# A change to a kernel

A Trainium2 kernel in raw Bass. Each change is traced through the code before it is run; then its result is given, and at the end why.

## The inputs

From the reference program:

~~~python
D_MODEL = 1024
BATCH = 1
SEQ = 256
DEPTH = 2
N_HEADS = 16
HEAD_DIM = D_MODEL // N_HEADS
Q_BLOCK = 128
POOL_WINDOWS = (2, 4, 8, 16)
N_POOL_GROUPS = len(POOL_WINDOWS)
POOL_CH = D_MODEL // N_POOL_GROUPS
N_EXPERTS = 32
N_EXPERT_GROUPS = 4
EXPERTS_PER_GROUP = N_EXPERTS // N_EXPERT_GROUPS
TOPK_GROUPS = 1
TOP_K = 2
D_FF_EXPERT = D_MODEL // 2
EXPERT_BLOCK = 256
N_MIXERS = 2
N_ATTN = (DEPTH + 1) // 2
N_POOL = DEPTH // 2
RMS_EPS = 1e-6
N_EVEN = (DEPTH + 1) // 2
N_ODD = DEPTH // 2
M_WIDTH = D_MODEL // 2
M_HEADS = 4
M_HEAD_DIM = M_WIDTH // M_HEADS
M_CONV = 4
QKV_BLOCK = 4
M_CHUNK = 64
S_WIDTH = D_MODEL // 2
S_GROUP = 16
S_GROUPS = S_WIDTH // S_GROUP
S_STATE = 64
DT_MIN = 1e-3
DT_MAX = 1e-1
IN_EVEN = 2 * M_WIDTH + S_WIDTH
MIX_EVEN = M_WIDTH + S_WIDTH
H_EXPAND = 128
H_HEADS = D_MODEL // H_EXPAND
H_WIDTH = H_HEADS * H_EXPAND
H_CHUNK = 64
IN_ODD = 4 * H_WIDTH
D_FF = -(-8 * D_MODEL // (3 * 256)) * 256
EPS = 1e-6
_drawn_inputs = setup_inputs
def setup_inputs(seed=0):
    out = dict(first_inputs(seed))
    for name, value in second_inputs(seed + 1).items():
        if name != "x":
            out[name + "_2"] = value
    return out
def setup_inputs(seed=0):
    import zlib
    import numpy as np
    out = dict(_drawn_inputs(seed))
    spreads = {}
    factors = {'ab_conv_b_2': 4.808,
     'ab_a_re_2': 200.0,
     'ab_b_glu_2': 27.221,
     'c_lb_raw_2': 7.749,
     'ab_a_im_2': 31.6,
     'ab_log_dt_2': 34.472,
     'ab_b_re_2': 43.696,
     'ab_b_im_2': 43.944,
     'ab_c_re_2': 43.12,
     'ab_c_im_2': 44.504}
    for name, (base, spread) in spreads.items():
        noise = np.random.default_rng([zlib.crc32(name.encode()), seed]).standard_normal(out[name].shape)
        drawn = base * np.exp(spread * noise) if base else spread * noise
        out[name] = __import__('jax').numpy.asarray(drawn.astype(out[name].dtype))
    for name, factor in factors.items():
        out[name] = (out[name] * factor).astype(out[name].dtype)
    return out
~~~

## The kernel

This version passes the check below. Parts that the changes do not touch are left out, as marked.

~~~python
from contextlib import ExitStack
import numpy as np
import concourse.bass as bass
from concourse import mybir
ALU = mybir.AluOpType
ACT = mybir.ActivationFunctionType
F32 = mybir.dt.float32
I32 = mybir.dt.int32
U32 = mybir.dt.uint32
AX = mybir.AxisListType
P = 128
D = 1024
S = 256
TT = S // P
KD = D // P
# ... lines 16 to 29 left out
S_WIDTH, S_GROUPS, S_STATE, S_GROUP = 512, 32, 64, 16
# ... lines 31 to 71 left out
VECTORS = [
    ("ada_b", 96), ("norm_mix_g", 16), ("c", 8), ("c_g_gain_2", 8),
    ("norm_g_2", 64), ("ab_conv_w_2", 16), ("c_lb_raw_2", 16), ("ab_conv_b_2", 4),
# ... lines 75 to 84 left out
class WeightRing:
    def __init__(self, buffer, landed, used):
# ... lines 87 to 93 left out
        self.next = 0
# ... lines 95 to 105 left out
    def take(self, pe, key):
        n = self.next
        self.next += 1
        want, _, k, m = self.units[n]
        assert want == key, (want, key)
        pe.wait_ge(self.landed[self.slots[n]], self.landed_at[n])
        return self.view(n, k, m)
def columns(w, c0, n):
    return w[:, c0:c0 + n].rearrange("(k p) n -> p k n", p=P)
def build_program(nc, A, out):
    with ExitStack() as ctx:
# ... lines 117 to 124 left out
        hT = sb("hT", [P, KD, S])
# ... lines 126 to 131 left out
        ps = ctx.enter_context(nc.psum_tensor("ps", [P, 8, 512], F32))
# ... lines 133 to 146 left out
        def col(name, i, n=1):
            return cols[:, col_at[name] + i:col_at[name] + i + n]
# ... lines 149 to 151 left out
            def take(*shape, dt=F32):
                n = int(np.prod(shape))
                v = arena[:, at[0]:at[0] + n]
                at[0] += n
                assert at[0] <= limit, at
                if dt is not F32:
                    v = v.bitcast(dt)
                names = "abcd"[:len(shape)]
                return v.rearrange(f"p ({' '.join(names)}) -> p {' '.join(names)}",
                                   **dict(zip(names, shape))) if len(shape) > 1 else v
# ... lines 162 to 166 left out
        ring = WeightRing(ring_buffer, weights_landed, weights_used)
        chain = {}
        uses = {"norm": 0, "scaled norm": 0, "turned norm": 0, "normed residual": 0}
# ... lines 170 to 174 left out
        def run_stages(name, eng):
            for n, f in enumerate(programs[name]):
# ... lines 177 to 191 left out
        def keep_busy(pe, count, bank):
            for _ in range(count):
                pe.matmul(ps[:, bank, 0:S], const("upto"), consts[:, 0:S], start=True, stop=True, skip_group_check=True)
# ... lines 195 to 197 left out
        take = carve()
# ... lines 199 to 218 left out
        def start_act(act):
# ... lines 220 to 223 left out
            act.activation(col("c", 0, 8), col("c", 0, 8), ACT.Silu)
# ... lines 225 to 233 left out
        take = carve(TABLES, 17 * 1024)
# ... lines 235 to 237 left out
        take = carve(LOW, TABLES)
        cosT, sinT = take(S_PAIRS, S), take(S_PAIRS, S)
        take = carve(LOW)
        pool_row, pool_w, pool_gain = take(D), take(KD, 256), take(D)
        take = carve(14720)
        router, router_bias = take(KD, N_EXPERTS), take(N_EXPERTS)
        router_loaded = sem("router_loaded")
        def s5_parameters():
# ... lines 246 to 251 left out
            c_in = take(2, 4, S_STATE)
# ... lines 253 to 259 left out
            def s5_loads(pool):
# ... lines 261 to 266 left out
                for n, name in enumerate(("ab_b_re_2", "ab_b_im_2")):
                    pool.dma_start(b_in[:, n, :, :], A[name][0].rearrange("(r g) n p -> (g n) r p", g=2)).then_inc(s5_wide_loaded, 16)
                for n, name in enumerate(("ab_c_re_2", "ab_c_im_2")):
                    pool.dma_start(c_in[:, n, :, :], A[name][0].rearrange("(c g) p n -> (g p) c n", c=4)).then_inc(s5_wide_loaded, 16)
# ... lines 271 to 320 left out
            def s5_second(pool):
# ... lines 322 to 331 left out
                for n in range(2):
# ... lines 333 to 336 left out
                    for g in range(2):
                        ins = pool.tensor_scalar(wide[:, :, g, :], c_in[:, n], const("odd16")[:, g:g + 1], 1.0 - 2.0 * n,
# ... lines 339 to 360 left out
        def s5_tables(pool):
            v = chain["pool"]
            R = S_PAIRS
            half_tmp = hT.rearrange("p k s -> p (k s)").rearrange("p (q s) -> p q s", q=S_PAIRS)
# ... lines 365 to 389 left out
        take = carve()
# ... lines 391 to 393 left out
        def spread(dve):
            v = chain["dve"]
            v(dve.memset(spread_c, 0.0))
            dve.tensor_copy(spread_c[:, :, WIDE - 1], col("c", 0, 8)).then_inc(c_spread, 1)
# ... lines 398 to 425 left out
        def condition_finish(dve, count, layer, n0, n1):
# ... lines 427 to 431 left out
            v(dve.tensor_tensor(by_row(flat)[:, n0:n1, :],
                                ps[:, COND, 0:48].rearrange("p (j n) -> p n j", j=4)[:, 0:n1 - n0, :],
                                by_row(col("ada_b", 48 * layer, 48))[:, n0:n1, :], ALU.add))
# ... lines 435 to 437 left out
            if n0 == 0:
                ins = dve.scalar_tensor_tensor(out=gain[:, layer, 0, :], in0=mod[:, layer, 1, :], scalar=1.0,
                                               in1=col("norm_mix_g", 8 * layer, 8), op0=ALU.add, op1=ALU.mult)
# ... lines 441 to 456 left out
        norm_signals = [sem(f"norm_{n}") for n in ("summed", "meaned", "rooted", "scaled", "turned")]
        x_ready, h_act, h_dve, h_first = sem("x_ready"), sem("h_act"), sem("h_dve"), sem("h_first")
# ... lines 459 to 462 left out
        class norm_steps:
            def __init__(self, scale_cols=None, shift_cols=None, turn=True, by4=False, x_at=None, bank=4, scaled=True):
                self.scale_cols, self.shift_cols, self.by4, self.x_at, self.bank = scale_cols, shift_cols, by4, x_at, bank
                self.u, self.turns = TT * uses["norm"], 4 * uses["turned norm"]
                self.scaled = TT * uses["scaled norm"]
                uses["norm"] += 1
                uses["turned norm"] += turn
# ... lines 470 to 473 left out
            def turned_to(self, k, t):
                on_dve = k in self.BY_DVE
                at = (self.BY_DVE if on_dve else self.BY_ACT).index(k) * P
                return hT[:, k, t * P:(t + 1) * P], ps[:, self.bank + 2 * t + on_dve, at:at + P]
# ... lines 478 to 484 left out
            def act_out(self, act, t):
                act.wait_ge(norm_signals[4], self.turns + 2 * t + 1)
                for k in self.BY_ACT:
                    o, i = self.turned_to(k, t)
                    act.activation(o, i, ACT.Identity, scale=self.scale_cols[:, k:k + 1],
# ... lines 490 to 503 left out
            def dve_out(self, dve, t):
                dve.wait_ge(norm_signals[4], self.turns + 2 * t + 2)
                for k in self.BY_DVE:
                    o, i = self.turned_to(k, t)
                    c = self.scale_cols[:, k:k + 1]
# ... lines 509 to 524 left out
        def first_norm():
# ... lines 526 to 539 left out
            def act_(act):
# ... lines 541 to 547 left out
            def dve_(dve):
# ... lines 549 to 555 left out
            stage(pe_, act_, dve_)
        head_norm_signals = [sem("heads_meaned"), sem("heads_rooted")]
        log_sigmoid_signals = [sem("log_sigmoid_exp"), sem("log_sigmoid_ln")]
        def attention():
# ... lines 560 to 575 left out
            v_tok = take(TT, D)
# ... lines 577 to 591 left out
            def proj_pe(pe):
                for c in range(4):
                    w = ring.take(pe, ("attn_in", c))
                    for j in range(4):
                        n = 4 * c + j
                        bank_free(pe, n)
                        for k in range(KD):
                            ins = pe.matmul(ps[:, n % BANKS, 0:S], w[:, k, j * P:(j + 1) * P], hT[:, k, :],
# ... lines 600 to 605 left out
                for c in range(4, 6):
                    w = ring.take(pe, ("attn_in", c))
                    for t in range(TT):
                        n = 16 + 2 * (c - 4) + t
                        bank_free(pe, n)
                        for k in range(KD):
                            ins = pe.matmul(ps[:, n % BANKS, :], hT[:, k, t * P:(t + 1) * P], w[:, k, :],
# ... lines 613 to 619 left out
                for t in range(TT):
                    for k in range(KD):
                        ins = pe.matmul(ps[:, 20 % BANKS, t * 16:(t + 1) * 16], hT[:, k, t * P:(t + 1) * P], w[:, k, :],
# ... lines 623 to 625 left out
            def take_projection(eng, n, copy):
# ... lines 627 to 629 left out
                else:
                    c, t = divmod(n - 16, 2)
                    copy(v_tok[:, t, c * 512:(c + 1) * 512], ps[:, n % BANKS, :]).then_inc(p_taken, 1)
# ... lines 633 to 685 left out
            turned, copied, mixed, stored = sem("attn_turned"), sem("attn_copied"), sem("attn_mixed"), sem("attn_stored")
# ... lines 687 to 701 left out
            def weigh(pe, i):
# ... lines 703 to 710 left out
                ins.then_inc(turned, 1)
            def mix(pe, i):
# ... lines 713 to 716 left out
                for j in range(2):
                    h = 2 * pair + j
                    for kt in range(qt + 1):
                        m = j * (qt + 1) + kt
                        ins = pe.matmul(ps[64 * j:64 * j + 64, 6, 0:P], v_tok[:, kt, h * 64:(h + 1) * 64],
# ... lines 722 to 726 left out
            def heads_pe(pe):
# ... lines 728 to 740 left out
                for t in range(TT):
                    for c, w in enumerate(units):
# ... lines 743 to 750 left out
            def heads_act(act):
                for i in range(N):
# ... lines 753 to 755 left out
                    if i >= 2:
                        act.wait_ge(turned, i - 1)
# ... lines 758 to 760 left out
            def heads_dve(dve, after):
                v = chain["dve"]
                for i in range(N + 3):
# ... lines 764 to 782 left out
                    if 2 <= i < N + 2:
                        m = i - 2
                        n = 2 * (m // 8 + 1) * P
                        dve.wait_ge(turned, m + 1)
# ... lines 787 to 814 left out
        quad_signals = [sem("quad_" + n) for n in (
            "picked", "weighted", "w_turned", "w_copied", "g_ready", "u_ready", "silu_done", "prod_done", "gathered",
# ... lines 817 to 819 left out
        def experts(layer, lead):
            lead_pe, lead_act, lead_dve, lead_pool, x_at = lead
            norm = norm_steps(gain[:, layer, 1, :], mod[:, layer, 3, :], by4=True, x_at=x_at)
            turns = uses["turned norm"]
# ... lines 824 to 888 left out
            def route_pe(pe):
                pe.wait_ge(router_loaded, 32)
                wait_h(pe, turns)
                for r in range(2):
                    for g in range(4):
                        ins = pe.matmul(ps[32 * g:32 * g + 32, 0, 0:S], router[:, 4 * r + g, :], hT[:, 4 * r + g, :],
# ... lines 895 to 903 left out
                keep_busy(pe, 9 if layer else 2, 0)
# ... lines 905 to 1087 left out
            (picked, weighted, w_turned, w_copied, g_ready, u_ready, silu_done, prod_done, gathered, xa_taken, xb_taken,
# ... lines 1089 to 1116 left out
            def quads_pe(pe):
                pe.drain().then_inc(combined, 1)
                keep_busy(pe, 5, 0)
# ... lines 1120 to 1130 left out
                def up(i, u0, phase, tokens, bank, ready, freed=weights_used, one=None):
# ... lines 1132 to 1141 left out
                    if phase:
                        ins.then_inc(ready, 1)
# ... lines 1144 to 1151 left out
                def down(i, phase, tokens, banks, freed=weights_used, one=None):
                    halves = [w.rearrange("p (k n) -> p k n", k=2) for h in range(2) for w in unit(i, 8 + 2 * phase + h, freed or one or weights_used)]
                    for half, bank in enumerate(banks):
# ... lines 1155 to 1166 left out
                def combine(b, weights, values, opens=False, freed=weights_used):
                    if opens:
                        pe.wait_ge(gates_taken, rows[-1][0])
                    for half in range(2):
                        pe.wait_ge(y_taken, 2 * b + (2 * j0 + 3 + half))
                        for t in range(TT):
                            ins = pe.matmul(ps[:, 2 * half + t, :], weights[:, t, :], values[:, half * 512:(half + 1) * 512],
# ... lines 1174 to 1236 left out
                ring.next += UNITS * FIRST_QUADS
# ... lines 1238 to 1245 left out
            def quads_act(act):
# ... lines 1247 to 1255 left out
                def silu(b, to, bank):
                    act.wait_ge(g_ready, i0 + b + 1)
                    act.activation(to, ps[:, bank, :], ACT.Silu).then_inc(silu_done, 1)
                def quad(i, b, overflow=False):
                    silu(b, silu_g, BG)
                    take_half(b + 1, xgT)
                def wide_quad(b):
                    take_half(b + 1, xgT_b)
                    silu(b, silu_g, BG)
                    silu(b + 1, silu_b, BXA)
                    take_half(b + 2, xgT)
                silu(0, silu_g, BG)
# ... lines 1268 to 1270 left out
                each_quad(act, quad, ((silu_done, 1), (xb_taken, 1)))
            def quads_dve(dve):
# ... lines 1273 to 1278 left out
                def build(count, between=None):
                    for n, a in enumerate((part, part2)):
# ... lines 1281 to 1284 left out
                    for n, a in enumerate((part, part2)):
# ... lines 1286 to 1303 left out
                def multiply(b, gated, bank, to=prod):
                    dve.wait_ge(silu_done, i0 + b + 1)
# ... lines 1306 to 1350 left out
            def all_pe(pe):
                lead_pe(pe)
                norm.pe_turn(pe, 0)
                keep_busy(pe, 6, norm.bank + 2)
                norm.pe_turn(pe, 1)
                keep_busy(pe, 3, 0)
# ... lines 1357 to 1372 left out
            def all_pool(pool):
# ... lines 1374 to 1377 left out
                if layer:
                    pool.wait_ge(combined, j0 + 1 + WIDE_QUAD + 2)
                    pool.dma_start(gates[:, 0, :], A["norm_final_g"].partition_broadcast(P)).then_inc(final_gain_loaded, 16)
                    for n, name in enumerate(("ab_wq_2", "ab_wk_2", "ab_wv_2")):
# ... lines 1382 to 1404 left out
        def pooling():
            norm = norm_steps(turn=False, x_at=new_x())
            scale_cols = gain[:, 1, 0, :]
            x_at = new_x()
            def channel(k):
                return hT[:, k, :], ps[:, 4 + k // 2, (k % 2) * S:(k % 2 + 1) * S], scale_cols[:, k:k + 1]
            def pe_(pe):
                keep_busy(pe, 10, 4)
# ... lines 1413 to 1423 left out
                for t in range(TT):
                    for g in range(4):
                        pe.wait_ge(*((pooled_act, 2 * (g // 2) + 2) if g % 2 else (pooled_dve, 2 * (g // 2) + 2)))
                        for k in range(2):
                            ins = pe.matmul(ps[:, 2 * (g // 2) + t, (g % 2) * 256:(g % 2 + 1) * 256],
                                            hT[:, 2 * g + k, t * P:(t + 1) * P], pool_w[:, 2 * g + k, :],
                                            start=(k == 0), stop=(k == 1))
                    ins.then_inc(pool_y, 1)
            def act_(act):
# ... lines 1433 to 1440 left out
            def dve_(dve, after):
# ... lines 1442 to 1455 left out
            return pe_, act_, dve_, None, x_at
        def final_norm():
            last = norm_steps(turn=False, x_at=new_x(), scaled=False)
            norm = norm_steps(col("norm_g_2", 0, 8), x_at=new_x())
            def pe_(pe):
                keep_busy(pe, 16, norm.bank)
                for t in range(TT):
                    norm.pe_turn(pe, t)
            def act_(act):
                for t in range(TT):
                    last.act_square(act, t)
                for t in range(TT):
                    last.act_root(act, t)
                for t in range(TT):
                    norm.act_square(act, t)
                    norm.act_root(act, t)
                for t in range(TT):
                    norm.act_out(act, t)
            def dve_(dve):
                add_from_psum(dve)
                dve.wait_ge(final_gain_loaded, 16)
                for t in range(TT):
                    last.dve_root(dve, t)
                    dve.scalar_tensor_tensor(out=x[:, t, :], in0=x[:, t, :], scalar=last.column(3, t), in1=gates[:, 0, :],
                                             op0=ALU.mult, op1=ALU.mult).then_inc(x_ready, 1)
                norm.dve_scale(dve, 0)
                norm.dve_scale(dve, 1)
                for t in range(TT):
                    norm.dve_out(dve, t)
            stage(pe_, act_, dve_)
        residual_signals = [sem(f"residual_{n}") for n in (
# ... lines 1487 to 1493 stand in the diff
            base = 4 * n
            ssq, ms, rt, rstd = small[:, 52:56], small[:, 56:58], small[:, 58:60], small[:, 60:62]
            u = TT * n
            if scale_cols is not None:
                turns = uses["turned norm"]
                uses["turned norm"] += 1
            halves = [slice(512 * half, 512 * half + 512) for half in range(2)]
            each = 1 if scale_cols is None else 2
# ... lines 1502 to 1509 stand in the diff
                    ins = act.activation(xn[:, t, halves[half]], ps[:, 2 * half + t, :], ACT.Square,
                                         accum_out=ssq[:, 2 * half + t:2 * half + t + 1])
                ins.then_inc(summed, 1)
                act.wait_ge(meaned, at(t))
                act.activation(rt[:, t:t + 1], ms[:, t:t + 1], ACT.Sqrt).then_inc(rooted, 1)
                if scale_cols is None:
                    return
                act.wait_ge(x_ready, x_at + t)
                act.activation(xn[:, t, :], x[:, t, :], ACT.Square, accum_out=ssq[:, t:t + 1]).then_inc(summed, 1)
                act.wait_ge(meaned, at(t) + 1)
                act.activation(rt[:, t:t + 1], ms[:, t:t + 1], ACT.Sqrt).then_inc(rooted, 1)
                for k in (2, 3, 6, 7):
                    act.wait_ge(turned, 2 * (u + t) + k // 4 + 1)
                    o, i = turned_to(k, t)
                    act.activation(o, i, ACT.Identity, scale=scale_cols[:, k:k + 1]).then_inc(h_act if t else h_first, 1)
            def dve_tile(dve, t):
                v = chain["dve"]
                dve.wait_ge(summed, at(t))
                m, r = ms[:, t:t + 1], rstd[:, t:t + 1]
                v(dve.tensor_tensor(m, ssq[:, t:t + 1], ssq[:, 2 + t:3 + t], ALU.add))
                dve.tensor_scalar(m, m, 1.0 / D, EPS, ALU.mult, ALU.add).then_inc(meaned, 1)
                dve.wait_ge(rooted, at(t))
                v(dve.reciprocal(r, rt[:, t:t + 1]))
                if t == 0:
                    dve.wait_ge(gain_loaded, 16 * (n + 1))
                for half in range(2):
                    ins = dve.scalar_tensor_tensor(out=xn[:, t, halves[half]], in0=ps[:, 2 * half + t, :], scalar=r,
                                                   in1=row_gain[:, halves[half]], op0=ALU.mult, op1=ALU.mult)
                v(ins)
                dve.tensor_tensor(x[:, t, :], x[:, t, :], xn[:, t, :], ALU.add).then_inc(x_ready, 1)
                if scale_cols is None:
                    return
                dve.wait_ge(summed, at(t) + 1)
                dve.tensor_scalar(m, ssq[:, t:t + 1], 1.0 / D, EPS, ALU.mult, ALU.add).then_inc(meaned, 1)
                dve.wait_ge(rooted, at(t) + 1)
                v(dve.reciprocal(r, rt[:, t:t + 1]))
                dve.tensor_scalar(xn[:, t, :], x[:, t, :], r, None, ALU.mult).then_inc(scaled, 1)
                for k in (0, 1, 4, 5):
                    dve.wait_ge(turned, 2 * (u + t) + k // 4 + 1)
                    o, i = turned_to(k, t)
                    dve.tensor_scalar(o, i, scale_cols[:, k:k + 1], None, ALU.mult).then_inc(h_dve if t else h_first, 1)
            def pe_tile(pe, t):
                if scale_cols is None:
# ... lines 1553 to 1559 stand in the diff
                    ins = pe.transpose(o, xn[:, t, k * P:(k + 1) * P], ident)
                    if k % 4 == 3:
                        ins.then_inc(turned, 1)
            def act_(act):
                for t in range(TT):
                    act_tile(act, t)
            def dve_(dve):
# ... lines 1567 to 1574 stand in the diff
                    for c, w in enumerate(units):
                        for k in range(KD):
                            ins = pe.matmul(ps[:, 2 * c + t, :], fT[:, k, t * P:(t + 1) * P], w[:, k, :],
                                            start=(k == 0), stop=(k == KD - 1))
                        ins.then_inc(block_ready, 1)
                        if t == TT - 1:
                            release(pe)
                for t in range(TT):
                    pe_tile(pe, t)
# ... lines 1584 to 1590 stand in the diff
            rows = [(r, min(4, FT - r)) for r in range(0, FT, 4)]
            n0 = len(ring.units)
            for c, n in chunks:
                ring.add(("w1", c), columns(w1, c, n), KD, n)
                ring.add(("w3", c), columns(w3, c, n), KD, n)
            for r, n in rows:
                ring.add(("w2", r), w2[r * P:(r + n) * P, :].rearrange("(k p) n -> p k n", p=P), n, D)
            stream.append(stream_units(n0, len(ring.units)))
            take = carve(0, 17 * 1024)
# ... lines 1600 to 1606 stand in the diff
                for c, n in chunks:
                    a = ring.take(pe, ("w1", c))
                    b = ring.take(pe, ("w3", c))
# ... lines 1610 to 1619 stand in the diff
                pe.wait_ge(act_ready, f0 + FT)
                def down(w, r, k, t):
                    for half in range(2):
                        ins = pe.matmul(ps[:, 2 * half + t, :], aT[:, r + k, t * P:(t + 1) * P],
                                        w[:, k, 512 * half:512 * half + 512], start=(r + k == 0), stop=(r + k == FT - 1))
                        if r + k == FT - 1:
                            ins.then_inc(block_ready, 1)
                for r, n in rows[:-2]:
                    w = ring.take(pe, ("w2", r))
                    for k in range(n):
                        for t in range(TT):
                            down(w, r, k, t)
                    release(pe)
                units = [(r, n, ring.take(pe, ("w2", r))) for r, n in rows[-2:]]
                for t in range(TT):
                    for r, n, w in units:
                        for k in range(n):
                            down(w, r, k, t)
                        if t == TT - 1:
                            release(pe)
                for t in range(TT):
                    pe_tile(pe, t)
            def act_(act):
                load_gain(act, 2 * layer + 1, A["norm_g_2"][layer, 3])
                for f in range(FT):
# ... lines 1645 to 1656 stand in the diff
            n0 = len(ring.units)
            for at, c in enumerate((2, 0, 1)):
                ring.add(("ab_in", c), columns(A["ab_w_in_2"][0], 512 * c, 512), KD, 512, slot=(4 + at) % RING)
            ring.add(("glu",), A["ab_w_glu_2"][0].rearrange("(k p) n -> p k n", p=P), 4, 512, slot=1)
            for c in range(2):
                ring.add(("ab_out", c), columns(A["ab_w_out_2"][0], 512 * c, 512), KD, 512, slot=4 + c)
            stream.append(stream_units(n0, len(ring.units)))
            scratch = ring_buffer[:, 2:4, :].rearrange("p r n -> p (r n)")
            take = carve(0, LOW)
            usT = take(4, S)
            PAD = M_CONV - 1
            xm = take(4, PAD + S + 1)
            szT = take(4, S)
            xcT = take(4, S)
            conv = take(4, S)
            v_ext = take(TT, M_HEADS, M_DIM + 1)
            t1, t2, t3, b_tok, a_tok, m_tok = (take(TT, 4) for _ in range(6))
            stats, mean_var = take(TT, 4, 6), take(TT, 4, 2)
            sd, rstd, shift = take(TT, 4), take(TT, 4), take(4)
            qkvT = scratch[:, 0:3072].rearrange("p (n s) -> p n s", n=12)
            spread = scratch[:, 3072:4608].rearrange("p (a b c) -> p a b c", a=3, b=4)
            h_tok = scratch[:, 4608:5632].rearrange("p (a b c) -> p a b c", a=TT, b=M_HEADS)
            a_rows, m_rows = scratch[:, 5632:5888], scratch[:, 5888:6144]
            z = scratch[:, 6144:8192].rearrange("p (a q s) -> p a q s", a=2, q=4)
            t_re, t_im = xn[:, 0, :].rearrange("p (q s) -> p q s", q=4), gates[:, 0, :].rearrange("p (q s) -> p q s", q=4)
            yT = xn[:, 1, :].rearrange("p (k s) -> p k s", k=4)
            mixT = hT
            W = 3 * P
            flat_h = hT.rearrange("p k s -> p (k s)")
# ... lines 1686 to 1706 left out
            def all_pe(pe):
# ... lines 1708 to 1713 left out
                def project(w, j, n, ks=range(KD)):
                    o = open_tile(n) if ks[0] == 0 else bank(n)
                    for k in ks:
                        ins = pe.matmul(o[:, 0:S], w[:, k, j * P:(j + 1) * P], hT[:, k, :], start=(k == 0), stop=(k == KD - 1))
# ... lines 1718 to 1728 left out
                def outputs(c):
# ... lines 1730 to 1732 left out
                    for i, (n, part) in enumerate(((0, z[:, 0]), (1, z[:, 1]), (1, t_re), (0, t_im))):
# ... lines 1734 to 1825 left out
                keep_busy(pe, 4, 6)
                for h in range(4):
                    if h < 3:
                        scores(h + 1)
                    else:
                        pe.wait_ge(num_taken, 2)
                        keep_busy(pe, 9, NUM[1])
# ... lines 1833 to 1835 left out
                keep_busy(pe, 3, GLU[0])
# ... lines 1837 to 1848 left out
                keep_busy(pe, 4, 6)
            def all_act(act):
# ... lines 1851 to 1853 left out
                load_gain(act, 0, A["norm_g_2"][0, 1])
# ... lines 1855 to 1858 left out
                take_tile(Z0, szT[:, 0, :], bank(Z0)[:, 0:S], ACT.Silu)
                act.wait_ge(conv_ready, 1)
                act.activation(xcT, conv, ACT.Silu).then_inc(conv_done, 1)
# ... lines 1862 to 1866 left out
                for h in range(4):
                    ins = act.activation(conv[:, h, :], xcT[:, h, :], ACT.Identity, scale=col("ab_skip_2", h))
# ... lines 1869 to 1874 left out
                for j in range(1, 4):
                    take_tile(Z + j, szT[:, j, :], bank(Z + j)[:, 0:S], ACT.Silu)
# ... lines 1877 to 1903 left out
                for n in range(4):
                    act.wait_ge(glu_ready, n + 1)
                    act.activation(mixT[:, 4 + n, :], ps[:, GLU[n], 0:S], ACT.Sigmoid, bias=col("ab_b_glu_2", n)).then_inc(sig_ready, 1)
            def all_dve(dve):
# ... lines 1908 to 1937 left out
                def take_y(c):
                    dve.wait_ge(y_ready, c + 1)
                    dve.scalar_tensor_tensor(out=yT[:, c, :], in0=usT[:, c, :], scalar=col("ab_d_2", c),
                                             in1=ps[:, Y, 0:S], op0=ALU.mult, op1=ALU.add).then_inc(y_taken, 1)
                def convolve(n):
                    dve.wait_ge(tile_taken, XM + n + 1)
                    v(dve.tensor_scalar(conv[:, n, :], xm[:, n, 0:S], col("ab_conv_w_2", n), col("ab_conv_b_2", n),
                                        ALU.mult, ALU.add))
                    for j in range(1, M_CONV):
                        ins = dve.scalar_tensor_tensor(out=conv[:, n, :], in0=xm[:, n, j:j + S], scalar=col("ab_conv_w_2", 4 * j + n),
# ... lines 1948 to 2009 left out
                def mlstm_out():
                    dve.wait_ge(skipped, 1)
                    for h in range(4):
                        dve.wait_ge(hnT_ready, h // 2 + 1)
                        v(dve.scalar_tensor_tensor(out=conv[:, h, :], in0=ps[:, 4 + h // 2, (h % 2) * S:(h % 2 + 1) * S],
                                                   scalar=col("ab_mh_gain_2", h), in1=conv[:, h, :], op0=ALU.mult, op1=ALU.add))
                        dve.tensor_tensor(mixT[:, h, :], conv[:, h, :], szT[:, h, :], ALU.mult)
                def glu_out(n):
                    dve.wait_ge(sig_ready, n + 1)
                    dve.tensor_tensor(mixT[:, 4 + n, :], yT[:, n, :], mixT[:, 4 + n, :], ALU.mult)
# ... lines 2020 to 2058 left out
                        floor()
                turned_in(3)
                weigh(0)
                scans(3, range(2))
                weigh(1)
                finish(0)
                scans(3, range(2, 4))
                weigh(2)
                finish(1)
                turn_out(3)
                weigh(3)
                finish(2)
                for h in range(2):
                    statistics(h)
                finish(3)
                take_y(3)
                for h in range(2, 4):
                    statistics(h)
                variances()
                normed()
                for n in range(3):
                    glu_out(n)
                mlstm_out()
                glu_out(3)
# ... lines 2083 to 2089 stand in the diff
            for c in UNIT_ORDER:
                ring.add(("c_in", c), columns(A["c_w_in_2"][0], 512 * c, 512), KD, 512)
            for c in range(2):
                ring.add(("c_out", c), columns(A["c_w_out_2"][0], 512 * c, 512), KD, 512)
            stream.append(stream_units(n0, len(ring.units)))
            take = carve(0, 17 * 1024)
            qT, kT, v_tok, gT, b = (take(8, S), take(8, S), take(TT, D), take(8, S), take(8, S))
            e_in, e_state, e_intra = (take(8, S) for _ in range(3))
            lb, lb1, p0, p1, pm = (take(8) for _ in range(5))
            b_last, decay = take(8, 4), take(8, 4)
            restart = take(S)
            ready, taken_a, taken_d, lb_in, lb_exp = (sem("c_" + n) for n in ("proj_ready", "taken_act", "taken_dve", "lb_in", "lb_exp"))
            tiles = [("f", n) for n in range(8)] + [("q", n) for n in range(8)] + \
                    [("i", n) for n in range(4)] + [("g", n) for n in range(8)]
            by_act = [n for n, (kind, _) in enumerate(tiles) if kind != "i"]
            by_dve = [n for n, (kind, _) in enumerate(tiles) if kind == "i"]
            def wait_bank(pe, n):
                if n >= 8:
                    m = n - 8
                    if m in by_act:
                        pe.wait_ge(taken_a, by_act.index(m) + 1)
                    else:
                        pe.wait_ge(taken_d, by_dve.index(m) + 1)
            def proj_pe(pe):
                n = 0
                for c in UNIT_ORDER:
                    w = ring.take(pe, ("c_in", c))
                    if c in (4, 5):
# ... lines 2118 to 2138 stand in the diff
                act.activation(p0, p0, ACT.Exp)
                act.activation(p1, p1, ACT.Exp).then_inc(lb_exp, 1)
                def evict(n):
# ... lines 2142 to 2148 stand in the diff
                for half in range(2):
                    hs = slice(4 * half, 4 * half + 4)
                    act.activation(e_in[:, hs, :], b[:, hs, :], ACT.Ln).then_inc(log_ready, 1)
                act.wait_ge(b_ready, 1)
                act.activation(e_in, b, ACT.Exp)
                act.activation(decay, b_last, ACT.Exp).then_inc(e_ready, 1)
                act.wait_ge(d_ready, 1)
                act.activation(e_state, b, ACT.Exp, scale=-1.0).then_inc(e_ready, 1)
                act.activation(e_intra, b, ACT.Exp).then_inc(e_ready, 1)
                for n in by_act[16:]:
                    evict(n)
            log_ready, b_ready, e_ready, d_ready, decayed = (
                sem("c_" + n) for n in ("log_ready", "b_ready", "e_ready", "d_ready", "decayed"))
            chunks = "p h (c s) -> p h c s"
            def proj_dve(dve):
                v = chain["dve"]
                v(dve.memset(restart, 1.0))
                v(dve.memset(restart.rearrange("p (c s) -> p c s", c=4)[:, :, 0:1], 0.0))
                r0, r1 = col("c_lb_raw_2", 0, 8), col("c_lb_raw_2", 8, 8)
                v(dve.tensor_tensor(pm, r0, r1, ALU.max))
                v(dve.tensor_tensor(p0, r0, pm, ALU.subtract))
                dve.tensor_tensor(p1, r1, pm, ALU.subtract).then_inc(lb_in, 1)
                dve.wait_ge(lb_exp, 1)
                v(dve.tensor_tensor(pm, p0, p1, ALU.add))
                v(dve.reciprocal(pm, pm))
                v(dve.tensor_tensor(p0, p0, pm, ALU.mult))
                v(dve.tensor_tensor(p1, p1, pm, ALU.mult))
                v(dve.tensor_tensor(lb, p0, p1, ALU.add))
                v(dve.tensor_tensor(lb, lb, p0, ALU.subtract))
                v(dve.tensor_scalar(lb1, lb, -1.0, 1.0, ALU.mult, ALU.add))
                for h in range(8):
                    dve.wait_ge(taken_a, h + 1)
                    ins = dve.tensor_scalar(b[:, h, :], kT[:, h, :], lb1[:, h:h + 1], lb[:, h:h + 1], ALU.mult, ALU.add)
                v(ins)
                dve.tensor_scalar(kT, b, -1.0, 1.0, ALU.mult, ALU.add).then_inc(decayed, 1)
                for h in range(8):
                    if h % 4 == 0:
                        dve.wait_ge(log_ready, h // 4 + 1)
                    ins = dve.tensor_tensor_scan(b[:, h, :], restart, e_in[:, h, :], 0.0, ALU.mult, ALU.add)
                v(ins)
                wide = b.rearrange(chunks, c=4)
                dve.tensor_copy(b_last, wide[:, :, :, H_CHUNK - 1]).then_inc(b_ready, 1)
                def take_v(n):
# ... lines 2192 to 2198 stand in the diff
                for h in range(8):
                    ins = dve.tensor_tensor(wide[:, h], wide[:, h], b_last[:, h, :].unsqueeze(2).to_broadcast([P, 4, H_CHUNK]),
                                            ALU.subtract)
                ins.then_inc(d_ready, 1)
                dve.tensor_tensor(e_in, e_in, qT, ALU.mult)
                for n in by_dve[2:]:
                    take_v(n)
                dve.wait_ge(e_ready, 2)
                dve.tensor_tensor(e_state, e_state, kT, ALU.mult)
                dve.wait_ge(e_ready, 3)
                v(dve.tensor_tensor(e_intra, e_intra, qT, ALU.mult))
                dve.memset(b, 0.0)
                dve.wait_ge(taken_a, 24)
                for h in range(8):
                    dve.tensor_scalar(gT[:, h, :], gT[:, h, :], col("c_g_gain_2", h), None, ALU.mult)
            stage(proj_pe, proj_act, proj_dve)
            flat = b.rearrange("p h s -> p (h s)")
            sc = flat[:, 0:512].rearrange("p (b t c) -> p b t c", b=2, t=TT)
            state = flat[:, 512:512 + 768].rearrange("p (b n c) -> p b n c", b=2, n=3)
            k_tok = flat[:, 1280:1280 + 512].rearrange("p (b t c) -> p b t c", b=2, t=TT)
            ssq = small[:, 0:16].rearrange("p (t h) -> p t h", t=TT)
            mask = const("bits_chunk").bitcast(U32)
            k_ready, k_taken, s_ready, s_taken, u_ready, states, o_ready, o_summed, o_taken = (
                sem("c_" + n) for n in ("k_ready", "k_taken", "s_ready", "s_taken", "u_ready", "states", "o_ready", "o_summed",
                                        "o_taken"))
            def heads_pe(pe):
# ... lines 2225 to 2235 left out
                def update(h):
# ... lines 2237 to 2240 left out
                    for c, (bank, at) in enumerate(((4, 0), (5, 0), (4, P))):
                        rows = slice(64 * (c % 2), 64 * (c % 2) + 64)
                        ins = pe.matmul(ps[:, bank, at:at + P], k_tok[rows, h % 2, c // 2, :], v_tok[rows, c // 2, head],
                                        start=True, stop=True)
                    ins.then_inc(u_ready, 1)
                def output(h):
# ... lines 2247 to 2251 left out
                    for t in range(TT):
                        o = ps[:, 6 + h % 2, t * P:(t + 1) * P]
                        pe.matmul(o, sc[:, h % 2, t, :], v_tok[:, t, head], start=True, stop=False, skip_group_check=True)
# ... lines 2255 to 2263 left out
                keep_busy(pe, 2, 7)
# ... lines 2265 to 2318 left out
            ms_ready, rt_ready = head_norm_signals
            o_scaled, oT_ready = sem("c_o_scaled"), sem("c_oT_ready")
            def out_dve(dve):
                v = chain["dve"]
                dve.tensor_scalar(ms, ssq, 1.0 / P, EPS, ALU.mult, ALU.add).then_inc(ms_ready, 1)
                dve.wait_ge(rt_ready, 2)
                v(dve.reciprocal(rstd, ms))
                for t in range(TT):
                    o = xn[:, t, :].rearrange("p (h c) -> p h c", h=8)
                    dve.tensor_tensor(o, o, rstd[:, t, :].unsqueeze(2).to_broadcast([P, 8, P]), ALU.mult).then_inc(o_scaled, 1)
                for bank in range(4):
                    dve.wait_ge(oT_ready, bank + 1)
                    dve.tensor_tensor(hT[:, 2 * bank:2 * bank + 2, :], ps[:, bank, :].rearrange("p (k s) -> p k s", k=2),
                                      gT[:, 2 * bank:2 * bank + 2, :], ALU.mult)
            def out_act(act):
                act.wait_ge(ms_ready, 2)
                act.activation(ms, ms, ACT.Sqrt).then_inc(rt_ready, 1)
            def out_pe(pe):
                keep_busy(pe, 9, 0)
                pe.wait_ge(o_scaled, 2)
                for k in range(KD):
                    for t in range(TT):
                        ins = pe.transpose(ps[:, k // 2, (k % 2) * S + t * P:(k % 2) * S + (t + 1) * P],
                                           xn[:, t, k * P:(k + 1) * P], ident)
# ... lines 2343 to 2349 stand in the diff
                lead = attention()
            elif name == "moe0":
                experts(0, lead)
            elif name == "layer1":
                lead = pooling()
            elif name == "moe1":
                experts(1, lead)
            elif name == "final":
                final_norm()
# ... lines 2359 to 2365 stand in the diff
                feed_forward(1, None)
        out_written = sem("out_written")
        n_stages = len(programs["pe"])
        block = ctx.enter_context(nc.Block())
        @block.sync
        def _(sp):
            for step in stream:
                step(sp)
            for t in range(TT):
                sp.wait_ge(x_ready, uses["x"] - TT + t + 1)
                sp.dma_start(out[0, t * P:(t + 1) * P, :], x[:, t, :]).then_inc(out_written, 16)
            sp.wait_ge(out_written, 16 * TT)
            sp.wait_ge(stage_done, 4 * n_stages)
        @block.tensor
        def _(pe):
            run_stages("pe", pe)
        @block.scalar
        def _(act):
            run_stages("act", act)
        @block.vector
        def _(dve):
            chain["dve"] = Chain(dve, dve_step)
            run_stages("dve", dve)
        @block.gpsimd
# ... lines 2390 to 2393 left out
INPUTS = [
    "x", "c", "norm_mix_g", "norm_ffn_g", "ada_w", "ada_b", "attn_w_in", "attn_f_bias", "attn_w_o", "pool_w",
    "pool_scale", "router_w", "router_bias", "exp_w1", "exp_w3", "exp_w2", "norm_final_g", "norm_g_2",
# ... lines 2397 to 2416 left out
~~~

## The check

Each version is built for the chip and then run in the instruction-level simulator with its race detector on. The run must end, and the outputs must be finite and agree with the reference within bounds. A version can fail by a data race, a semaphore race, a deadlock, NaN or inf, wrong values, a read of memory that it has not written, or a refusal by the build. The simulator fills memory that was never written with NaN and refuses most reads of bytes that still belong to an earlier tile. The race detector takes semaphore waits and drains, with what follows from them, as order. Queue order serves between TensorE's matmuls and transposes, except in the row-tile case below; on another engine it does not order a compute instruction's write after an earlier compute instruction's read, whatever the distance. It also counts as data races, when nothing orders them, two engines on one PSUM bank and 32-partition quadrant, reads included; two matmuls from different row tiles of one tiling mode into one bank and quadrant; and two Pool instructions in which different Q7 cores both read or both write the same 16 partitions, the cores being counted from each operand's start partition. A wait on an engine's compute instruction covers its earlier compute instructions. Most reads of SBUF or PSUM bytes last written under another tensor's name are refused, padding included.

## Change 1, to the kernel above

~~~diff
--- before.py
+++ after.py
@@ -1487,7 +1487,7 @@
             "gain_loaded", "summed", "meaned", "rooted", "scaled", "turned")]
         def load_gain(act, n, gain_row):
             act.dma_start(gates[:, (n + 1) % 2, :], gain_row.partition_broadcast(P)).then_inc(residual_signals[0], 16)
-        def residual_norm(ready, n, scale_cols):
+        def residual_norm(ready, n, scale_cols, ahead=None):
             gain_loaded, summed, meaned, rooted, scaled, turned = residual_signals
             x_at = new_x()
             row_gain = gates[:, (n + 1) % 2, :]
@@ -1502,8 +1502,8 @@
             def at(t):
                 return 2 * u + each * t + 1
             def turned_to(k, t):
-                o = (k % 2) * S + t * P
-                return hT[:, k, t * P:(t + 1) * P], ps[:, 4 + k // 2, o:o + P]
+                bank, o = (4 + k // 2, (k % 2) * S) if t == 0 else (4 + k // 2 % 2, (k % 2 + 2 * (k // 4)) * P)
+                return hT[:, k, t * P:(t + 1) * P], ps[:, bank, o:o + P]
             def act_tile(act, t):
                 act.wait_ge(ready, base + 2 * t + 2)
                 for half in range(2):
@@ -1553,7 +1553,7 @@
                     return
                 if t:
                     pe.wait_ge(h_first, 8 * (turns + 1))
-                    keep_busy(pe, 14, 4)
+                    ahead(pe)
                 pe.wait_ge(scaled, u + t + 1)
                 for k in range(KD):
                     _, o = turned_to(k, t)
@@ -1567,8 +1567,8 @@
                 for t in range(TT):
                     dve_tile(dve, t)
             return pe_tile, act_, dve_
-        def project_out(tag, fT, n, scale_cols):
-            pe_tile, act_, dve_ = residual_norm(block_ready, n, scale_cols)
+        def project_out(tag, fT, n, scale_cols, ahead):
+            pe_tile, act_, dve_ = residual_norm(block_ready, n, scale_cols, ahead)
             def pe_(pe):
                 units = [ring.take(pe, (tag, c)) for c in range(2)]
                 for t in range(TT):
@@ -1584,7 +1584,24 @@
             stage(pe_, act_, dve_)
         block_ready = sem("block_ready")
         ffn_signals = [sem(f"ffn_{n}") for n in ("up_ready", "silu_done", "act_ready")]
-        def feed_forward(layer, scale_cols):
+        NEXT_BANKS = (0, 2, 6, 7, 1, 3, 4, 5)
+        F_AHEAD, C_AHEAD = 2, 4
+        def up_ahead(pe):
+            weights = [ring.take(pe, (name, 0)) for name in ("w1", "w3")]
+            ring.next -= 2
+            for f in range(F_AHEAD):
+                for i, w in enumerate(weights):
+                    for k in range(KD):
+                        pe.matmul(ps[:, NEXT_BANKS[f], i * S:i * S + P], w[:, k, f * P:(f + 1) * P], hT[:, k, 0:P],
+                                  start=(k == 0), stop=(k == KD - 1))
+        def c_ahead(pe):
+            w = ring.take(pe, ("c_in", 2))
+            ring.next -= 1
+            for j in range(C_AHEAD):
+                for k in range(KD):
+                    pe.matmul(ps[:, NEXT_BANKS[j], 0:P], w[:, k, j * P:(j + 1) * P], hT[:, k, 0:P],
+                              start=(k == 0), stop=(k == KD - 1))
+        def feed_forward(layer, scale_cols, ahead=None):
             w1, w3, w2 = A["ffn_w1_2"][layer], A["ffn_w3_2"][layer], A["ffn_w2_2"][layer]
             FT = F_FF // P
             chunks = [(c, min(512, F_FF - c)) for c in range(0, F_FF, 512)]
@@ -1600,7 +1617,7 @@
             aT = take(FT, S)
             silu = take(2, S)
             up_ready, silu_done, act_ready = ffn_signals
-            pe_tile, act_after, dve_after = residual_norm(block_ready, 2 * layer + 1, scale_cols)
+            pe_tile, act_after, dve_after = residual_norm(block_ready, 2 * layer + 1, scale_cols, ahead)
             f0 = FT * layer
             def pe_(pe):
                 f = 0
@@ -1610,10 +1627,11 @@
                     for j in range(n // P):
                         if f >= 8:
                             pe.wait_ge(act_ready, f0 + f - 7)
+                        s0 = P if f < F_AHEAD else 0
                         for i, w in enumerate((a, b)):
                             for k in range(KD):
-                                ins = pe.matmul(ps[:, f % 8, i * S:(i + 1) * S], w[:, k, j * P:(j + 1) * P], hT[:, k, :],
-                                                start=(k == 0), stop=(k == KD - 1))
+                                ins = pe.matmul(ps[:, NEXT_BANKS[f % 8], i * S + s0:(i + 1) * S], w[:, k, j * P:(j + 1) * P],
+                                                hT[:, k, s0:S], start=(k == 0), stop=(k == KD - 1))
                         ins.then_inc(up_ready, 1)
                         f += 1
                     pe.drain().then_inc(weights_used, 2)
@@ -1645,12 +1663,12 @@
                     act.wait_ge(up_ready, f0 + f + 1)
                     if f >= 2:
                         act.wait_ge(act_ready, f0 + f - 1)
-                    act.activation(silu[:, f % 2, :], ps[:, f % 8, 0:S], ACT.Silu).then_inc(silu_done, 1)
+                    act.activation(silu[:, f % 2, :], ps[:, NEXT_BANKS[f % 8], 0:S], ACT.Silu).then_inc(silu_done, 1)
                 act_after(act)
             def dve_(dve):
                 for f in range(FT):
                     dve.wait_ge(silu_done, f0 + f + 1)
-                    dve.tensor_tensor(aT[:, f, :], silu[:, f % 2, :], ps[:, f % 8, S:2 * S], ALU.mult).then_inc(act_ready, 1)
+                    dve.tensor_tensor(aT[:, f, :], silu[:, f % 2, :], ps[:, NEXT_BANKS[f % 8], S:2 * S], ALU.mult).then_inc(act_ready, 1)
                 dve_after(dve)
             stage(pe_, act_, dve_)
         def mixer_ab():
@@ -2083,7 +2101,7 @@
             stage(all_pe, all_act, all_dve)
             scratch_used = 4 * len(programs["pe"])
             stream.append(lambda sp: sp.wait_ge(stage_done, scratch_used))
-            project_out("ab_out", mixT, 0, col("norm_g_2", 16, 8))
+            project_out("ab_out", mixT, 0, col("norm_g_2", 16, 8), up_ahead)
         def mixer_c():
             n0 = len(ring.units)
             UNIT_ORDER = (2, 3, 0, 1, 4, 5, 6, 7)
@@ -2118,21 +2136,22 @@
                         for t in range(TT):
                             wait_bank(pe, n)
                             for k in range(KD):
-                                ins = pe.matmul(ps[:, n % 8, :], hT[:, k, t * P:(t + 1) * P], w[:, k, :],
+                                ins = pe.matmul(ps[:, NEXT_BANKS[n % 8], :], hT[:, k, t * P:(t + 1) * P], w[:, k, :],
                                                 start=(k == 0), stop=(k == KD - 1))
                             ins.then_inc(ready, 1)
                             n += 1
                     else:
                         for j in range(4):
                             wait_bank(pe, n)
+                            s0 = P if n < C_AHEAD else 0
                             for k in range(KD):
-                                ins = pe.matmul(ps[:, n % 8, 0:S], w[:, k, j * P:(j + 1) * P], hT[:, k, :],
+                                ins = pe.matmul(ps[:, NEXT_BANKS[n % 8], s0:S], w[:, k, j * P:(j + 1) * P], hT[:, k, s0:S],
                                                 start=(k == 0), stop=(k == KD - 1))
                             ins.then_inc(ready, 1)
                             n += 1
                     release(pe)
                 wait_bank(pe, n)
-                keep_busy(pe, 4, n % 8)
+                keep_busy(pe, 4, NEXT_BANKS[n % 8])
             def proj_act(act):
                 load_gain(act, 2, A["norm_g_2"][1, 1])
                 act.wait_ge(lb_in, 1)
@@ -2142,7 +2161,7 @@
                     kind, i = tiles[n]
                     act.wait_ge(ready, n + 1)
                     o, f = {"q": (qT, ACT.Silu), "f": (kT, ACT.Sigmoid), "g": (gT, ACT.Silu)}[kind]
-                    act.activation(o[:, i, :], ps[:, n % 8, 0:S], f).then_inc(taken_a, 1)
+                    act.activation(o[:, i, :], ps[:, NEXT_BANKS[n % 8], 0:S], f).then_inc(taken_a, 1)
                 for n in by_act[:16]:
                     evict(n)
                 act.wait_ge(decayed, 1)
@@ -2192,7 +2211,7 @@
                     _, i = tiles[n]
                     dve.wait_ge(ready, n + 1)
                     c, t = divmod(i, 2)
-                    dve.tensor_copy(v_tok[:, t, c * 512:(c + 1) * 512], ps[:, n % 8, :]).then_inc(taken_d, 1)
+                    dve.tensor_copy(v_tok[:, t, c * 512:(c + 1) * 512], ps[:, NEXT_BANKS[n % 8], :]).then_inc(taken_d, 1)
                 for n in by_dve[:2]:
                     take_v(n)
                 dve.wait_ge(e_ready, 1)
@@ -2343,7 +2362,7 @@
                     if k % 2:
                         ins.then_inc(oT_ready, 1)
             stage(out_pe, out_act, out_dve)
-            project_out("c_out", hT, 2, col("norm_g_2", 48, 8))
+            project_out("c_out", hT, 2, col("norm_g_2", 48, 8), up_ahead)
         for name in STAGES:
             if name == "layer0":
                 first_norm()
@@ -2359,7 +2378,7 @@
             elif name == "mixer_ab":
                 mixer_ab()
             elif name == "ffn0":
-                feed_forward(0, col("norm_g_2", 32, 8))
+                feed_forward(0, col("norm_g_2", 32, 8), c_ahead)
             elif name == "mixer_c":
                 mixer_c()
             elif name == "ffn1":
~~~

### Trace

1. The hunks, in order.
- `residual_norm`, `project_out` and `feed_forward` gain a parameter `ahead`.
- `turned_to`: new PSUM places in banks 4 to 7 for the transposes of `xn`.
- `pe_tile`: `keep_busy(pe, 14, 4)` becomes `ahead(pe)`, after the `h_first` wait.
- New `NEXT_BANKS`, `up_ahead` (banks 0, 2) and `c_ahead` (banks 0, 2, 6, 7). Both call `ring.take` and rewind `ring.next`.
- `feed_forward`: up matmuls, the Silu and the DVE multiply move to `NEXT_BANKS[f % 8]`; for f < 2 only tokens 128:256 are computed.
- `mixer_c`: the projection, `evict`, `take_v` and `keep_busy` move to `NEXT_BANKS[n % 8]`; for n < 4 only tokens 128:256.
- Call sites: `up_ahead` for `ab_out` and `c_out`, `c_ahead` for `ffn0`, none for `ffn1`.

2. New layout of `turned_to`. For t = 0: bank `4 + k // 2`, columns `(k % 2) * 256` to +128. These are the old places for t = 0.
For t = 1, `k // 2 % 2` is `(k // 2) % 2`, and the column is `(k % 2 + 2 * (k // 4)) * 128`:
- k = 0, 1: bank 4, columns 0, 128
- k = 2, 3: bank 5, columns 0, 128
- k = 4, 5: bank 4, columns 256, 384
- k = 6, 7: bank 5, columns 256, 384
The eight places are disjoint and end at column 512. Banks 6 and 7 are free during t = 1.

3. Do the t = 1 transposes overwrite t = 0 data not yet read? DVE and ACT each raise `h_first` four times for t = 0. PE runs `pe.wait_ge(h_first, 8 * (turns + 1))` before `ahead` and the transposes, so all eight copies are complete. That wait also orders the reads of `hT[:, k, 0:P]` in `ahead` after their writers.

4. Are the banks of `ahead` free? Banks 0 and 2 are `ps[:, 2 * half + 0, :]`, the t = 0 output of the block. ACT reads them in its Square and DVE in its `scalar_tensor_tensor`. Both come earlier on those engines than the copies that raise `h_first`, and a wait on an engine's compute instruction covers its earlier compute instructions. While `ahead` runs, `act_tile(1)` and `dve_tile(1)` read `ps[:, 2 * half + 1, :]`, banks 1 and 3. Banks 6 and 7 held t = 0 transposes, also covered by `h_first`. No access of `ahead` shares a bank with a live reader.

5. Who reads the transposes, and when, for t = 1? PE writes k = 0 to 7 in order and runs `if k % 4 == 3: ins.then_inc(turned, 1)`. With u = 0 (n = 0), `turned` is 2 after t = 0, becomes 3 after k = 3 of t = 1, and 4 after k = 7.
DVE loops `for k in (0, 1, 4, 5)` with `dve.wait_ge(turned, 2 * (u + t) + k // 4 + 1)`. For k = 0 and 1 this is 3; for k = 4 and 5 it is 4.
ACT loops `for k in (2, 3, 6, 7)` with the same expression: 3 for k = 2 and 3, then 4.
In the old layout, reads released at 3 touched banks 4 and 5, while the remaining transposes k = 4 to 7 wrote banks 6 and 7.

6. Does that separation survive? At `turned` = 3, DVE reads k = 0 from `ps[:, 4, 0:128]` and k = 1 from `ps[:, 4, 128:256]`. PE goes straight on to k = 4, which writes `ps[:, 4, 256:384]`, and k = 5, which writes `ps[:, 4, 384:512]`. The printed body of the loop `for k in range(KD)` holds only `turned_to`, the transpose and the increment, so no wait stands between k = 3 and k = 4. DVE's wait for 3 covers only transposes up to k = 3. PE does not wait on `h_dve` in this loop. The DVE read and the PE write are therefore unordered, on bank 4 and all four quadrants.
ACT has the same fault: it reads k = 2, 3 from bank 5 at `turned` = 3, while k = 6, 7 write `ps[:, 5, 256:512]`.
The columns are disjoint, which does not help. The Trainium skill, "PSUM — Partial Sum Buffer", states that two engines on one bank and quadrant collide whether or not they touch the same columns, and that PSUM must be guarded by bank, not by address. The check counts this as a data race. It holds on every schedule, first in `project_out("ab_out", ...)` at t = 1, and again for n = 1 and n = 2. For n = 3 `scale_cols` is None and no transpose runs.

7. The ring. `up_ahead` takes `("w1", 0)` and `("w3", 0)`, units that `feed_forward` adds only when it is called later. The stage bodies are functions run from `run_stages` inside the block, after the loop over `STAGES`, so `self.units` is full by then. In `project_out` the two out units have been taken, so `ring.next` points at `("w1", 0)`, given the stage order printed. In `ffn0` all `w2` units are taken and the next is `("c_in", 2)`, the head of `UNIT_ORDER`. The rewinds of 2 and 1 match the takes, and the second `take` repeats a wait already met.
Can the load wait on something later than this stage? `mixer_ab` appends `sp.wait_ge(stage_done, scratch_used)`, counted before `project_out` adds its stage, so it is met before that stage's end. The out units are released before `pe_tile`. `stream_units`, `ring.add` and `release` are left out, so slot waits cannot be traced further.

8. Accumulation bits. In `up_ahead`, f = 0 writes bank 0 at columns 0:128 (i = 0), then 256:384 (i = 1), each a closed group of eight. The main loop then writes 128:256 and 384:512 with `start=(k == 0)`. The same skill page says a first matmul clears the bank's written-bits but leaves data in place, so the early halves stay readable. No two groups are open together. Together the four groups cover columns 0:512, which Silu (0:256) and the multiply (256:512) read. In `c_ahead`, j = 0 to 3 fill columns 0:128 of banks 0, 2, 6, 7, and n = 0 to 3 with `s0 = P` fill 128:256, using the same weight slice. Between `ahead` and the next stage, only banks 4 and 5 are written.

9. Bank reuse in the main loops. `NEXT_BANKS` is a permutation of 0 to 7, applied to writer and readers alike. For f = 8 the bank is 0 and `act_ready >= f0 + 1` frees it; for f = 21 it is `NEXT_BANKS[5]` = 3, last used by f = 13 and freed by `f0 + 14`. `wait_bank` with m = n − 8 maps the same way. The last `keep_busy` has n = 28, bank `NEXT_BANKS[4]` = 1, after the wait for tile 20. The down matmuls follow `act_ready >= f0 + FT`. These all close.

10. The removed `keep_busy(pe, 14, 4)` held no wait. `ahead` is None only for `ffn1`, where `pe_tile` returns before the call.

11. Weighing. The new operands are legal, the new reads are of written bytes, and the ring shows no printed deadlock. The one fault found is step 6: reads of banks 4 and 5 released at the first `turned` increment of t = 1, unordered against the transposes k = 4 to 7 into the same banks. The forecast is a data race by PSUM bank conflict, first in the `ab_out` residual norm.

Verdict before the run: it fails with a data race (chance of passing: 4 in 100).

### Result

The version failed with a data race.

~~~text
PsumBankConflict: PSUM bank conflict (core 0): DVE READ(ps) and the earlier PE WRITE(ps) both use PSUM bank 4, partitions 0-31, and nothing orders them: the earlier instruction is PE instruction #3501 and engine DVE is only synchronized with PE instructions through #3499.
Prior Instruction I-5016 :  PE Matmult out=[dt.float32@ps_set+2432:[[4096, 128], [1, 128]]] in=[dt.float32@consts_set:[[2288, 128], [1, 128]], dt.float32@xn_set+1664:[[2048, 128], [1, 128]]] start_tensor_calc=True stop_tensor_calc=True is_transpose=True tile_size=(128, 128) tile_position=(0, 0) 
Current Instruction I-9256 : DVE TensorScalarPtr wait:S[residual_turned]>=3 out=[dt.float32@hT_set+128:[[2048, 128], [1, 128]]] in=[dt.float32@ps_set+2048:[[4096, 128], [1, 128]], dt.float32@cols_set+144:[[384, 128], [1, 1]]] op0=AluOpType.mult reverse0=False op1=AluOpType.bypass reverse1=False apply_transpose=False is_tensor_scalar_addr=False is_scalar_tensor_tensor=False is_tensor_tensor_scan=False negate_second_output=False  update:S[h_dve]++1
~~~

## Trying a fix

Step 6 found this fault. PE #3501 is the k = 5 transpose, at `ps_set+2432`, column 384 of bank 4; DVE, released by `residual_turned>=3` and synchronized through #3499 (k = 3), reads column 0 there. ACT has the same slip in bank 5. The second four need other banks.

~~~diff
--- before.py
+++ after.py
@@ -1503,5 +1503,6 @@
                 return 2 * u + each * t + 1
             def turned_to(k, t):
-                bank, o = (4 + k // 2, (k % 2) * S) if t == 0 else (4 + k // 2 % 2, (k % 2 + 2 * (k // 4)) * P)
+                bank = 2 * (k // 2) - 3 if t and k >= 4 else 4 + k // 2
+                o = (k % 2) * S + t * P
                 return hT[:, k, t * P:(t + 1) * P], ps[:, bank, o:o + P]
             def act_tile(act, t):
~~~

For t = 1, k = 0 to 3 stay in banks 4 and 5, while k = 4, 5 go to bank 1 and k = 6, 7 to bank 3. PE's `scaled` wait follows DVE's reads of banks 1 and 3 and, through `summed`, ACT's. `ahead` keeps 0, 2, 6 and 7. Remaining risks are the left-out `run_stages`, which may touch bank 0 between stages, and the left-out ring slots. Both look likely sound. Chance of passing: 86 in 100.

The patched version passed the check.

The pass confirms that moving k = 4 to 7 at t = 1 to banks 1 and 3 cures the fault in the simulator; the patched version was not run on a chip. No wait is added, nothing of the change is given up, and readers released at count 3 can still overlap the later transposes. Another place to mend is the pair of `turned` waits, at the cost of that overlap. The forecast's remarks on `run_stages` and the ring slots were guesses at left-out lines.

## Why change 1 failed

The rule comes from the Trainium skill, "PSUM — Partial Sum Buffer": two engines must not use one bank and quadrant at once, even at disjoint columns. Before the change, k = 4 to 7 of t = 1 went to banks 6 and 7, so the transposes that followed the first increment wrote no bank that its readers touched.

On a chip an overlap would raise `PSUM_COLLISION` and could corrupt the reads (not run).

The trace in hindsight. Step 6 decided it, on the layout of step 2 and the counts of step 5. The ACT fault on bank 5 was not reported; the patched version does not have it. Step 7 rested on left-out lines: `stream_units`, `ring.add`, `release`, the body of `run_stages` and the order of `STAGES`. The patched version leaves the ring takes, `ahead` and `NEXT_BANKS` unchanged, and its pass bears out steps 4 and 7 to 9 for the simulator.

To carry over. When a change packs TensorE outputs into fewer PSUM banks, list for each semaphore count which banks the released readers touch and which banks TensorE still writes after that increment. Each of those writes must be ordered either before the read or after it wherever the two share a bank and quadrant, whatever the columns.
